# A change to a kernel

A Trainium2 kernel in raw Bass. Each change is traced through the code before it is run; then its result is given, and at the end why.

## The inputs

From the reference program:

~~~python
D_MODEL = 1024
BATCH = 1
SEQ = 512
DEPTH = 1
N_META = 16
HEAD_DIM = 64
SWA_Q_HEADS = D_MODEL // (2 * HEAD_DIM)
SWA_KV_HEADS = max(SWA_Q_HEADS // 4, 1)
SWA_GROUP = SWA_Q_HEADS // SWA_KV_HEADS
FOX_HEADS = D_MODEL // (2 * HEAD_DIM)
SWA_Q_W = SWA_Q_HEADS * HEAD_DIM
SWA_KV_W = SWA_KV_HEADS * HEAD_DIM
FOX_W = FOX_HEADS * HEAD_DIM
D_MIX = SWA_Q_W + FOX_W
OFF_QA = SWA_Q_W
OFF_KA = OFF_QA + SWA_KV_W
OFF_VA = OFF_KA + SWA_KV_W
OFF_QB = OFF_VA + FOX_W
OFF_KB = OFF_QB + FOX_W
OFF_VB = OFF_KB + FOX_W
D_PROJ = OFF_VB + FOX_HEADS
WINDOW = 128
BLOCK = 128
N_BUCKETS = 32
MAX_DISTANCE = 128
D_FF = -(-8 * D_MODEL // (3 * 256)) * 256
EPS = 1e-6
NEG_INF = -1e30
DEPTH_2 = 2
CONF_WIDTH = 512
CONF_KERNEL = 31
SC_WIDTH = 512
SC_KERNEL = 3
MLA_HEADS = 8
QK_NOPE = 64
QK_ROPE = 32
V_HEAD = 64
Q_LORA = 384
KV_LORA = 256
MLA_WIDTH = MLA_HEADS * V_HEAD
ROPE_THETA = 10000.0
Q_BLOCK = 128
N_BRANCH = 3
LN_EPS = 1e-5
RMS_EPS = 1e-6
ADA_SCALE = 0.5
def setup_inputs(seed=0):
    out = dict(first_inputs(seed))
    for name, value in second_inputs(seed + 1).items():
        if name != "x":
            out[name + "_2"] = value
    return out
def setup_inputs(seed=0):
    import zlib
    import numpy as np
    out = dict(_drawn_inputs(seed))
    spreads = {}
    factors = {'sinks': 8.0,
     'b_ada_2': 4.742,
     'conv_a_w_2': 3.335,
     'conv_a_b_2': 8.0,
     'ln_a_g_2': 8.0,
     'ln_a_b_2': 8.0,
     'w_a_out_2': 3.112,
     'q_norm_g_2': 8.0,
     'kv_norm_g_2': 8.0,
     'w_uq_2': 8.0,
     'w_ukv_2': 5.327,
     'w_c_out_2': 5.282}
    for name, (base, spread) in spreads.items():
        noise = np.random.default_rng([zlib.crc32(name.encode()), seed]).standard_normal(out[name].shape)
        drawn = base * np.exp(spread * noise) if base else spread * noise
        out[name] = __import__('jax').numpy.asarray(drawn.astype(out[name].dtype))
    for name, factor in factors.items():
        out[name] = (out[name] * factor).astype(out[name].dtype)
    return out
~~~

## The kernel

This version passes the check below. Parts that the changes do not touch are left out, as marked.

~~~python
import math
from contextlib import ExitStack
import numpy as np
import concourse.bass as bass
from concourse import mybir
ALU = mybir.AluOpType
ACT = mybir.ActivationFunctionType
AX = mybir.AxisListType
F32 = mybir.dt.float32
F32R = mybir.dt.float32r
I32 = mybir.dt.int32
P = 128
T = 512
NM = 16
D = 1024
KD = D // P
DH = 64
HEADS = 8
# ... lines 19 to 50 left out
KEYS = T + 3 * NM
# ... lines 52 to 67 left out
    def __init__(self, eng, sem, base=0):
        self.eng, self.sem, self.base, self.n = eng, sem, base, 0
# ... lines 70 to 89 left out
BATCHES = 2 * HEADS * 2
FOX_BATCHES = BATCHES // 2
S_Q2, S_QA, S_OF, S_OW = 6, 7, 9, 11
Q2_TILES, QA_TILES, OF_TILES = 2, 4, 8
DENSE_STEPS = KD * (Q2_TILES + QA_TILES) + 4 * OF_TILES
# ... lines 95 to 99 left out
def dense_step(i):
    n1 = KD * (Q2_TILES + QA_TILES)
# ... lines 102 to 105 left out
    return Q2_TILES + QA_TILES + t, (i - n1) % 4, 4, S_OF + t // 4, t % 4
# ... lines 107 to 112 left out
def batch_blocks(j):
    first = j // 2 % 2 == 0
    if j < FOX_BATCHES:
        return (0, 3) if first else (1, 2)
    return (0, 1) if first else (2, 3)
def batch_keys(j, b):
    return NM + P * (b + 1 if j < FOX_BATCHES else min(b, 1) + 1)
def batch_columns(j):
    first, second = batch_blocks(j)
    n1, n2 = batch_keys(j, first), batch_keys(j, second)
    c2 = T - (NM + T) // 2 if j < FOX_BATCHES and second == 3 else T
    return ((first, n1, 0, 0), (second, n2, c2, n1))
def batch_turned(j):
    first, second = batch_blocks(j)
# ... lines 127 to 131 left out
def program(nc, a, out):
    ctx = ExitStack()
    with ctx:
        base = (nc.sbuf_base + 31) // 32 * 32
        at = [base]
        def sb_at(name, shape, dt, offset):
            assert offset + 4 * int(np.prod(shape[1:])) <= nc.sbuf_usable_end // 32 * 32, name
            return nc.alloc_sbuf_tensor_at(name, shape, dt, offset=offset)
        def sb(name, shape, dt=F32, offset=None):
            if offset is not None:
                at[0] = offset
            t = sb_at(name, shape, dt, at[0])
            at[0] += (4 * int(np.prod(shape[1:])) + 31) // 32 * 32
            return t
        def sem(name):
            return ctx.enter_context(nc.semaphore(name))
        h = sb("h", [P, KD, T])
        o_xh = at[0]
        Xh1 = sb("Xh1", [P, KD, NM + T], F32R)
        Xh = sb_at("Xh", [P, KD, T], F32R, o_xh)
        o_xl = at[0]
        Xl1 = sb("Xl1", [P, KD, NM + T], F32R)
        Xl = sb_at("Xl", [P, KD, T], F32R, o_xl)
        Xf = sb_at("Xf", [P, KD, T], F32, o_xl)
        o_wlo = at[0]
        w_raw = sb("w_raw", [P, NBUF, SLOT])
        w_lo = sb_at("w_lo", [P, NBUF, SLOT], F32R, o_wlo)
        o_whi = at[0]
        w_hi = sb("w_hi", [P, NBUF, SLOT], F32R)
        ident = sb("ident", [P, P])
        ones = sb("ones", [P, P])
        mask = sb("mask", [P, NM + 384 + P])
        vec1 = sb("vec1", [P, 4 * KD])
        vec2 = sb("vec2", [P, LAYERS, NV2])
        ropec = sb("ropec", [P, 4])
        ada = sb("ada", [P, LAYERS * 24])
        eps = sb("eps", [P, 2])
        pos = sb_at("pos", [P, T], I32, at[0])
        rope_q = sb("rope_q", [P, T])
        o_sq = at[0]
        sq = sb("sq", [P, 2, T])
# ... lines 173 to 178 stand in the diff
        rinv = sb("rinv", [P, 4])
        esink = sb("esink", [P, 4])
        ada_sum = sb("ada_sum", [P, 2])
        rs = sb("rs", [P, NB])
        ri = sb("ri", [P, NB])
        warm = sb("warm", [P, 1])
        rim = sb("rim", [P, 1])
        lnp = sb("lnp", [P, 4, KD])
        bfc = sb("bfc", [P, 1])
        sinkb = sb("sinkb", [P, 8])
        nsink = sb("nsink", [P, 8])
        tab = sb("tab", [33, 8])
# ... lines 191 to 194 left out
        R0 = at[0] = in_phase(at[0])
        o_qb = at[0]
        Qb = sb("Qb", [P, HEADS, T])
        Qa = sb("Qa", [P, 4, T])
        o_kb = at[0]
        Kb = sb("Kb", [P, HEADS, NM + T])
        o_ka = at[0]
        at[0] += 4 * KEYS
        V = sb("V", [P, NB, 640])
        Vm = sb("Vm", [P, 640])
        y1 = sb_at("y1", [P, KD, T], F32, o_qb)
        o_fox = [in_phase(o_kb + 8 * (NM + T) * i) for i in range(4)]
        assert all(o + 8 * T <= o_kb + 8 * (NM + T) * (i + 1) for i, o in enumerate(o_fox))
        fox_h = [sb_at(f"fox_h{i}", [P, T], F32R, o_fox[i]) for i in range(4)]
        fox_l = [sb_at(f"fox_l{i}", [P, T], F32R, o_fox[i] + 4 * T) for i in range(4)]
        oh = [t[:, :] for t in fox_h] + [Xh[:, 4 + i, :] for i in range(4)]
        ol = [t[:, :] for t in fox_l] + [Xl[:, 4 + i, :] for i in range(4)]
        o_b0 = at[0]
        bias0 = sb("bias0", [P, HEADS, NM + P])
        bias1 = sb("bias1", [P, HEADS, NM + 2 * P])
        o_p = at[0]
        Pr = sb("Pr", [P, 2, 2 * NM + 5 * P])
        PT = sb("PT", [P, 2, 5 * P])
        PTm = sb("PTm", [P, 2, 2 * P], offset=o_p + 15040)
        o_end = at[0]
        brow = sb_at("brow", [P, 1, ROW], F32, o_qb)
        tabb_hi = sb("tabb_hi", [33, HEADS, REPS], F32R, offset=o_p)
        o_hot = at[0]
        onehot = sb("onehot", [33, ROW])
        onehot_r = sb_at("onehot_r", [33, ROW], F32R, o_hot)
        tabb_lo = sb("tabb_lo", [33, HEADS, REPS], F32R)
        assert at[0] <= o_end
        cum = sb("cum", [8, NM + T], offset=o_end)
        metaT = sb("metaT", [P, KD, NM])
        accm = sb("accm", [P, NM])
# ... lines 230 to 236 stand in the diff
        act = sb("act", [P, KF, T], offset=R0)
        y = sb("y", [P, KD, T])
        act_h = sb("act_h", [P, 4, T], F32R)
        act_l = sb("act_l", [P, 4, T], F32R)
        ada_w = sb("ada_w", [P, 2, D])
        cact = sb("cact", [P, D])
        sgate = sb_at("sgate", [P, 2, T], F32, R0 + KF * 4 * T + 4 * D)
        ada_prod = sb("ada_prod", [P, D], offset=R0 + KF * 4 * T)
        Q = sb("Q", [P, HEADS, T], offset=R0 + 256)
        K = sb("K", [P, HEADS, T])
        Vc = sb("Vc", [P, NB, T])
        o_pc = at[0]
        Pc = sb("Pc", [P, tri(NB) * P])
        PTc = [sb("PTc0", [P, tri(NB) * P]), sb_at("PTc1", [P, tri(NB) * P], F32, o_sq + 4 * T)]
        o_yc = at[0]
        yc_h = sb("yc_h", [P, KC, T], F32R)
        yc_l = sb("yc_l", [P, KC, T], F32R)
        o_cg = at[0]
        cg = sb("cg", [P, KC, T])
        o_ain = at[0]
        ain = sb("ain", [P, KC, TAPS - 1 + T])
        o_ring = at[0] = in_phase(at[0])
        ag = sb("ag", [P, KC, T])
        Qh, Ql, Kh, Kl = (sb_at(name, [P, T], F32R, o_ring + 4 * T * i)
                          for i, name in enumerate(("Qh", "Ql", "Kh", "Kl")))
# ... lines 262 to 268 left out
        assert at[0] <= o_cg
        cacc = sb("cacc", [P, KC, T], offset=R0)
        o_bx = at[0]
        bx = sb("bx", [P, KC, CB - 1 + T])
        o_yb = at[0] = in_phase(at[0])
        yb_h = sb("yb_h", [P, KC, T], F32R)
        yb_l = sb("yb_l", [P, KC, T], F32R)
        o_m = at[0]
        btmp = sb("btmp", [P, 4, T])
        assert at[0] <= o_yc
        m = sb("m", [P, KD, T], offset=o_m)
        assert at[0] <= o_yc
        gt = sb("gt", [P, 4, T], offset=o_bx)
        assert at[0] <= o_yb
# ... lines 283 to 288 left out
        def bank(b, n=T, p0=0, p1=P, c0=0):
            return ps[p0:p1, b * T + c0:b * T + c0 + n]
# ... lines 291 to 312 left out
        w_lo_done = sem("w_lo_done")
        tile_full = sem("tile_full")
        slot_done = sem("slot_done")
        bank_read = [sem("bank_read0"), sem("bank_read1")]
        sq_ready = sem("sq_ready")
        sq_added = sem("sq_added")
        sum_full = sem("sum_full")
        factor_done = sem("factor_done")
        r_spread = sem("r_spread")
        mean_added = sem("mean_added")
        mean_full = sem("mean_full")
        delta_done = sem("delta_done")
        m_spread = sem("m_spread")
# ... lines 326 to 331 stand in the diff
        x_lo = sem("x_lo")
        rt_done = sem("rt_done")
        t_ready = sem("t_ready")
        hi_done = sem("hi_done")
        lo_done = sem("lo_done")
        dve_own = sem("dve_own")
        act_own = sem("act_own")
        init_done = sem("init_done")
        meta_sq = sem("meta_sq")
        meta_sum = sem("meta_sum")
        meta_full = sem("meta_full")
        meta_rt = sem("meta_rt")
        wf_ready = sem("wf_ready")
# ... lines 345 to 353 left out
        pads_zero = sem("pads_zero")
# ... lines 355 to 361 left out
        s_full = sem("s_full")
# ... lines 363 to 382 left out
        rope_done = sem("rope_done")
# ... lines 384 to 404 left out
        scratch = nc.dram_tensor("bias_scratch", (HEADS, P * ROW + ROW), F32, kind="Internal").ap()
# ... lines 406 to 408 left out
        def _(sp):
            for i in range(4):
                sp.dma_start(h[:, 2 * i:2 * i + 2, :], a["xT"][:, 2 * i:2 * i + 2, :]).then_inc(x_in[i], 16)
                c = slice(i * SLOT // 4, (i + 1) * SLOT // 4)
                sp.dma_start(w_raw[:, 0, c], a["w"][0, :, c]).then_inc(w0_in[i], 16)
            def load(g):
                sp.dma_start(w_raw[:, g % NBUF, :], a["w"][g, :, :]).then_inc(w_landed[g % NBUF], 16)
            for g in range(1, N_SLOTS):
                if g >= NBUF:
                    sp.wait_ge(slot_done, g - NBUF + 1)
                load(g)
            for c in range(2):
                for i in range(4):
                    sp.wait_ge(ln_out, KD * c + 2 * i + 2)
                    sp.dma_start(out[:, 2 * i:2 * i + 2, HC * c:HC * (c + 1)],
                                 h[:, 2 * i:2 * i + 2, HC * c:HC * (c + 1)]).then_inc(out_done, 16)
            sp.wait_ge(out_done, 128)
# ... lines 426 to 432 stand in the diff
            pool.wait_ge(x_in[3], 16)
            for dst, src in ((mask, "mask"), (vec2, "vec2"), (ropec, "ropec")):
                view = dst[:, :, :] if len(dst.shape) == 3 else dst[:, :]
                pool.dma_start(view, a[src]).then_inc(consts_in, 16)
            pool.dma_start(bfc[0:8, :], a["b_forget"].rearrange("(h o) -> h o", o=1)).then_inc(consts_in, 16)
            pool.dma_start(sinkb[:, :], a["sinks"].partition_broadcast(P)).then_inc(consts_in, 16)
            pool.dma_start(pos[:, :], a["positions"].partition_broadcast(P)).then_inc(pos_in, 16)
            def add_up(n, norm, tiles):
                if not (isinstance(norm, int) and norm == 0):
                    pool.wait_ge(consts_in, 16 * N_CONST)
                    pool.wait_ge(sum_full, norm)
                (first, s0, c0), (second, s1, c1) = tiles[:2]
                pool.wait_ge(s0, c0)
                pool.wait_ge(s1, c1)
                nc.gpsimd.tensor_tensor(acc[:, :], first, second, ALU.add).then_inc(sq_added, 2)
                for j, (src, ready, count) in enumerate(tiles[2:]):
# ... lines 449 to 451 left out
            def squares(k0, n, ready):
                return [(sq[:, (k0 + j) % 2, :], sq_ready, ready + (j + 1)) for j in range(n)]
            pool.wait_ge(brow_done, 1)
            for hd in range(HEADS):
# ... lines 456 to 458 left out
            pool.wait_ge(brow_out, 16 * HEADS)
            nc.gpsimd.memset(Qb[DH:P, :, :], 0.0).then_inc(rows_zero, 1)
            def skew(dst, c0, n):
                src = scratch[:, c0:c0 + P * (ROW - 1)].rearrange("h (p r) -> p h r", r=ROW - 1)[:, :, 0:n]
# ... lines 463 to 465 left out
            pool.dma_start(Kb[64:65, :, :], cum[:, :]).then_inc(aug_in, 16)
            pool.dma_start(Qb[65:66, :, :], ncum[:, NM:NM + T]).then_inc(aug_in, 16)
            skew(bias0[:, :, P:P + NM], ROW_W + P - 1 + P, NM)
            skew(bias0[:, :, 0:P], P - 1 + P, P)
            skew(bias1[:, :, P:P + NM], ROW_W + P - 1, NM)
            skew(bias1[:, :, 0:P], P - 1, P)
            skew(bias1[:, :, P + NM:2 * P + NM], P - 1 + P, P)
            pool.wait_ge(r_copied, 1)
            for t in range(Q2_TILES + QA_TILES):
                pool.wait_ge(bank_read[t % 2], Q_READ[t % 2] + t // 2)
                if t < Q2_TILES:
                    q, wide = Qb[0:DH, 4 + 2 * t:6 + 2 * t, :], R[0:DH, :].rearrange("p (e n) -> p e n", e=1)
                    nc.gpsimd.tensor_tensor(q, q, wide.to_broadcast([DH, 2, T]), ALU.mult).then_inc(q_scaled, 1)
# ... lines 479 to 484 stand in the diff
                pool.dma_start(ada_w[:, t % 2, :], a["w_ada"][t, :, :]).then_inc(adaw_in[t % 2], 16)
            for t in range(2):
                load_ada(t)
            for t in range(2, LAYERS * 24):
                pool.wait_ge(ada_done, t)
                load_ada(t)
            for L in range(LAYERS):
                n, norm = SQ1 + SQ2 * L, NORM1 + NORM2 * L
                nsq = SQ1 + SQUARES2 * L
                add_up(n, norm, squares(0, 3, nsq))
                add_up(n + 3, norm + 1, squares(1, 2, nsq + 3))
                pool.wait_ge(aug_in, 32)
# ... lines 497 to 499 left out
                nc.gpsimd.tensor_copy(K[DH:P, :, :], krope[DH:P, 0:1, :].to_broadcast([DH, HEADS, T])
                                      ).then_inc(kpe_spread, 1)
                pool.wait_ge(kpe_spread, L + 1)
                for hd in range(HEADS):
                    pool.wait_ge(qk_hi, HEADS * L + (hd + 1))
                    nc.gpsimd.tensor_tensor(Ql[:, :], Q[:, hd, :], Qh[:, :], ALU.subtract)
                    nc.gpsimd.tensor_tensor(Kl[:, :], K[:, hd, :], Kh[:, :], ALU.subtract).then_inc(qk_split, 1)
# ... lines 507 to 515 left out
        def _(pe):
# ... lines 517 to 530 left out
            def w(g, c0, n=P):
                return w_hi[:, g % NBUF, c0:c0 + n], w_lo[:, g % NBUF, c0:c0 + n]
# ... lines 533 to 550 left out
            def token_sums(norm, n_added, late, b):
# ... lines 552 to 554 left out
                for t in range(NB):
                    last = nc.tensor.matmul(bank(b, 1, c0=t), acc[:, t * P:(t + 1) * P], ones[:, 0:1], start=t == 0,
                                            stop=not late and t == NB - 1)
                for i in late:
                    pe.wait_ge(sq_ready, KD * norm + i + 1)
                    for t in range(NB):
                        last = nc.tensor.matmul(bank(b, 1, c0=t), sq[:, i % 2, t * P:(t + 1) * P], ones[:, 0:1],
                                                start=False, stop=i == KD - 1 and t == NB - 1)
                last.then_inc(sum_full, 1)
            def spread(n, b):
                pe.wait_ge(factor_done, n)
                for t in range(NB):
                    last = nc.tensor.matmul(bank(b, P, c0=P * t), ri[:, t:t + 1].to_broadcast([P, P]), ident[:, :],
                                            start=True, stop=True)
                last.then_inc(r_spread, 1)
            def bias_rows():
# ... lines 571 to 573 left out
                for o_, c in ((bank(4, ROW_W), slice(0, ROW_W)), (bank(5, ROW_M), slice(ROW_W, ROW))):
# ... lines 575 to 578 left out
            def joined(k, half, cut=HALF):
                c = slice(cut, NM + T) if half else slice(0, cut)
# ... lines 581 to 598 left out
            for k in range(KD):
# ... lines 600 to 608 left out
                if k == 2:
                    pe.wait_ge(meta_sum, 1)
                    nc.tensor.matmul(bank(B_O, NM), ones[:, :], accm[:, :], start=True, stop=True)
                    nc.tensor.matmul(bank(B_O, 1, 0, NM, c0=32), accm[:, :], ones[:, 0:1], start=True, stop=True
# ... lines 613 to 625 left out
            for t in range(NB):
                nc.tensor.transpose(bank(4, P, c0=P * t), va[:, NM + t * P:NM + (t + 1) * P], ident[:, :])
# ... lines 628 to 634 left out
            for g in (3, 4):
                split_ready(g)
                for t in range(NB):
                    if g == 3 and t % 2 == 0:
                        pe.wait_ge(bank_read[t // 2], fills.f[t // 2].val())
                    for kk in range(4):
                        k = 4 * (g - 3) + kk
                        whi, wlo = w(g, kk * T, T)
                        c = slice(NM + t * P, NM + (t + 1) * P)
# ... lines 644 to 659 left out
                          ).then_inc(tile_full if j == 0 else slot_done, 1)
            def buffer(j, c0, n, p1=P):
                return ps[0:p1, 2 * T * (1 + j % 2) + c0:2 * T * (1 + j % 2) + c0 + n]
            def fox_scores(j):
                hd = batch_head(j)
                for b, n, c0, _ in batch_columns(j):
                    q = Qb[:, hd, b * P:(b + 1) * P]
                    if b == 3:
                        nc.tensor.matmul(buffer(j, c0, HALF), q, Kb[:, hd, 0:HALF], start=True, stop=True)
                        last = nc.tensor.matmul(buffer(j, T, HALF), q, Kb[:, hd, HALF:n], start=True, stop=True)
                    else:
                        last = nc.tensor.matmul(buffer(j, c0, n), q, Kb[:, hd, 0:n], start=True, stop=True)
                return last
# ... lines 673 to 681 stand in the diff
                    pe.wait_ge(pt_done, j - 1)
                if j == 4:
                    pe.wait_ge(bank_read[1], q1_fill)
                if j == FOX_BATCHES // 2:
                    for b in range(2):
                        pe.wait_ge(bank_read[b], q2_fills[b])
                    pe.wait_ge(q_scaled, Q2_TILES)
# ... lines 689 to 695 stand in the diff
                units = batch_columns(j)
                for i, (_, _, _, r0) in enumerate(units):
                    r0 += 0 if j < FOX_BATCHES else P
                    nc.tensor.transpose(buffer(j, P * i, P, NM), Pr[:, j % 2, r0:r0 + NM], ident[:, :])
                r0_of = {b: r0 for b, _, _, r0 in units}
                for m_, (b, k) in enumerate(batch_turned(j)):
                    kk = k if j < FOX_BATCHES else k - max(b - 1, 0)
                    c = r0_of[b] + P * kk + (NM if j < FOX_BATCHES or kk else 0)
                    last = nc.tensor.transpose(buffer(j, 2 * P + P * m_, P), Pr[:, j % 2, c:c + P], ident[:, :])
                last.then_inc(t_full, 1)
            def values(j):
                if j % 4 == 1 and j >= 8:
                    pe.wait_ge(o_lo, j // 4 - 1)
                pe.wait_ge(pt_done, j + 1)
                first, second = batch_blocks(j)
# ... lines 711 to 714 left out
                for e in range(2):
                    hd = batch_head(j - 1 + e)
                    cols = slice(P + DH * hd, P + DH * (hd + 1)) if hd < HEADS else slice(DH * e, DH * (e + 1))
                    head = bank(B_O + j // 4 % 2, T, DH * e, DH * (e + 1)).rearrange("p (b q) -> p b q", b=NB)
                    both = head[:, first:second + 1:second - first, :]
                    heads.append((cols, head, both))
                for e, (cols, head, both) in enumerate(heads):
                    nc.tensor.matmul(both, Vm[:, cols], pair(PTm[:, e, :]), start=True, stop=False)
                m_ = 0
                while m_ < len(turned):
                    b, k = turned[m_]
                    n = 2 if m_ + 1 < len(turned) and turned[m_ + 1][1] == k else 1
                    c = slice(P * m_, P * (m_ + n))
                    m_ += n
                    for e, (cols, head, both) in enumerate(heads):
# ... lines 730 to 737 left out
            def dense(until):
                nonlocal done
                for i in range(done, until):
# ... lines 741 to 747 left out
                    else:
                        if tile == Q2_TILES + QA_TILES:
                            pe.wait_ge(o_lo, k + 1)
                        whi, wlo = w(g, k * T + j * P)
                        xh, xl = oh[k], ol[k]
                    last = mm3(bank(tile % 2), whi, wlo, xh, xl, k == 0, k == n - 1)
                    if k == n - 1:
                        last.then_inc(slot_done if j == (1 if g < S_OF else 3) else tile_full, 1)
                done = until
            def window_step(k, tiles):
                pe.wait_ge(o_lo, 4 + k + 1)
                for j in tiles:
                    if k == 0 and j < 2:
                        wait_fill(fills, j)
                    whi, wlo = w(S_OW, k * T + j * P)
# ... lines 763 to 769 stand in the diff
            pe.wait_ge(bank_read[0], fills.f[0].val())
            q1_fill = fills.f[1].val()
            scores(0)
            scores(1)
            dense(dense_until(-1))
            for j in range(BATCHES):
                transposes(j)
                dense(dense_until(j))
                if j + 2 < BATCHES:
                    scores(j + 2)
                if j == BATCHES - 1:
                    split_ready(S_OW)
                    window_step(0, (0, 1))
# ... lines 783 to 841 left out
            def down_slot(q):
# ... lines 843 to 857 left out
                else:
                    pe.wait_ge(al_done, 2 * q + 2)
                    for c in range(2):
                        cs = slice(HC * c, HC * (c + 1))
# ... lines 862 to 874 left out
            def down_sums(c, b):
# ... lines 876 to 879 left out
                for i, src in enumerate((acc[:, :], sq[:, 0, :], sq[:, 1, :])):
                    if i:
                        pe.wait_ge(sq_ready, n + (KD - 2 + i))
                    for t in range(2):
                        last = nc.tensor.matmul(bank(b, 1, c0=t), src[:, HC * c + t * P:HC * c + (t + 1) * P],
                                                ones[:, 0:1], start=i == 0 and t == 0, stop=i == 2 and t == 1)
                last.then_inc(sum_full, 1)
            def down_spread(c, b):
                pe.wait_ge(factor_done, 4 + c)
                for t in range(2):
                    last = nc.tensor.matmul(bank(b, P, c0=P * t), ri[:, 2 * c + t:2 * c + t + 1].to_broadcast([P, P]),
# ... lines 891 to 898 left out
            def block_sums(b, src, c, start, stop=False):
                for t in range(2):
                    last = nc.tensor.matmul(bank(b, 1, c0=t), src[:, HC * c + t * P:HC * c + (t + 1) * P], ones[:, 0:1],
# ... lines 902 to 926 left out
            def block_spread(b, col, c):
                for t in range(2):
                    last = nc.tensor.matmul(bank(b, P, c0=P * t), col[:, 2 * c + t:2 * c + t + 1].to_broadcast([P, P]),
# ... lines 930 to 937 left out
            for L in range(LAYERS):
# ... lines 939 to 948 left out
                for c in range(2):
                    cs = slice(HC * c, HC * (c + 1))
                    for k in range(KD):
# ... lines 952 to 965 left out
                        for i in range(4):
# ... lines 967 to 969 left out
                            last = mm3(bank(2 + i, HC, c0=HC * c), whi, wlo, Xh[:, k, cs], Xl[:, k, cs],
# ... lines 971 to 1012 left out
                U0 = NB * HEADS * L
# ... lines 1014 to 1020 left out
                for hd in range(HEADS):
                    for b in range(NB):
                        if hd:
                            pe.wait_ge(pt2_done, U0 + (NB * (hd - 1) + b + 1))
                        rows, keys = slice(b * P, (b + 1) * P), slice(0, P * (b + 1))
                        if b == 0:
                            last = nc.tensor.matmul(bank(2, P), Q[:, hd, rows], K[:, hd, keys], start=True, stop=True)
                        else:
                            if b == 1:
                                pe.wait_ge(qk_split, HEADS * L + (hd + 1))
# ... lines 1031 to 1034 left out
                    for b in range(NB):
                        pe.wait_ge(p2_done, U0 + (NB * hd + b + 1))
                        for k in range(b + 1):
                            last = nc.tensor.transpose(bank(2 + b, P, c0=P * k),
# ... lines 1039 to 1046 left out
                    for b in range(NB):
                        for k in range(b + 1):
                            for e in range(2):
                                last = nc.tensor.matmul(bank(B_O, P, DH * e, DH * (e + 1), c0=P * b),
                                                        Vc[:, k, DH * (hd - 1 + e):DH * (hd + e)],
# ... lines 1052 to 1054 left out
                for s in range(L_A + HEADS, L_M):
# ... lines 1056 to 1066 left out
                for br, (yh, yl) in enumerate(((yc_h, yc_l), (yb_h, yb_l))):
# ... lines 1068 to 1093 left out
                for c in range(2):
                    cs = slice(HC * c, HC * (c + 1))
                    for j in range(2):
                        wait_fill(fills, j)
                        for k in range(KD):
# ... lines 1099 to 1108 left out
                            last = mm3(bank(j, HC, c0=HC * c), whi, wlo, Xh[:, k, cs], Xl[:, k, cs], k == 0, k == KD - 1)
# ... lines 1110 to 1117 left out
        def _(sc):
            def act_(o_, i_, f, **kw):
                return nc.scalar.activation(o_, i_, f, **kw)
            def slot_hi(g, part=None):
# ... lines 1122 to 1129 left out
                c = slice(0, SLOT) if part is None else slice(part * SLOT // 4, (part + 1) * SLOT // 4)
                last = act_(w_hi[:, g % NBUF, c], w_raw[:, g % NBUF, c], ACT.Copy)
# ... lines 1132 to 1139 left out
            def hi(dst, n, k, src=None):
                sc.wait_ge(t_ready, n + 1)
                act_(dst, tmp[:, k % 2, :] if src is None else src, ACT.Copy).then_inc(hi_done, 1)
# ... lines 1143 to 1155 left out
            def bias_rows():
                sc.wait_ge(brow_full, 1)
                act_(brow[:, 0, 0:ROW_W], bank(4, ROW_W), ACT.Copy)
                act_(brow[:, 0, ROW_W:ROW], bank(5, ROW_M), ACT.Copy).then_inc(brow_done, 1)
# ... lines 1160 to 1167 left out
            act_(Xh1[:, :, 0:NM], mg, ACT.Copy).then_inc(meta_hi, 1)
# ... lines 1169 to 1172 left out
            for q in range(4):
# ... lines 1174 to 1178 left out
                if q == 2:
                    sc.wait_ge(wf_in, 16)
                    act_(wf_hi[:, :, :], wf[:, :, :], ACT.Copy).then_inc(wf_ready, 1)
            sc.wait_ge(meta_full, 1)
            act_(rim[0:NM, :], bank(B_O, 1, 0, NM, c0=32), ACT.Sqrt, bias=eps[0:NM, 0:1])
# ... lines 1184 to 1190 left out
            act_(R[:, :], bank(5), ACT.Copy).then_inc(r_copied, 1)
            tf.add(8)
            bias_rows()
            sc.wait_ge(logits_read, 1)
            sc.wait_ge(consts_in, 16 * N_CONST)
            act_(fx[:, :], fx[:, :], ACT.Identity, bias=bfc[0:8, :]).then_inc(act_own, 1)
            sc.wait_ge(act_own, 1)
            act_(cum[:, :], fx[:, :], ACT.Abs).then_inc(act_own, 1)
            sc.wait_ge(act_own, 2)
            act_(cum[:, :], cum[:, :], ACT.Exp, scale=-1.0).then_inc(act_own, 1)
            sc.wait_ge(act_own, 3)
            act_(cum[:, :], cum[:, :], ACT.Ln, bias=ones[0:8, 0:1]).then_inc(f_log, 1)
            slot_hi(3)
            slot_hi(4)
# ... lines 1205 to 1210 stand in the diff
            slot_hi(6)
            slot_hi(7)
            def exps(j):
                k0 = 2 * (j % 2)
                base = 2 * T * (1 + j % 2)
                sc.wait_ge(max_done, j + 1)
                if j >= 2:
                    sc.wait_ge(t_full, j - 1)
                if j >= FOX_BATCHES:
                    i = batch_head(j) - HEADS
                    hs = i // 2 + 4 * (i % 2)
                    act_(esink[:, k0:k0 + 2], nmax[:, k0:k0 + 2], ACT.Exp, bias=sinkb[:, hs:hs + 1]
                         ).then_inc(sink_done, 1)
                for i, (_, n, c0, r0) in enumerate(batch_columns(j)):
                    act_(Pr[:, j % 2, r0:r0 + n], ps[:, base + c0:base + c0 + n], ACT.Exp, scale=-1.0,
                         bias=nmax[:, k0 + i:k0 + i + 1], accum_out=rsum[:, k0 + i:k0 + i + 1]).then_inc(exp_done, 1)
            def turned_copy(j):
# ... lines 1228 to 1232 left out
                act_(PT[:, j % 2, 0:n], ps[:, c + 2 * P:c + 2 * P + n], ACT.Copy)
                act_(PTm[0:NM, j % 2, :], ps[0:NM, c:c + 2 * P], ACT.Copy).then_inc(pt_done, 1)
            def out_hi(i):
# ... lines 1236 to 1238 left out
                act_(oh[i], bank(B_O + i % 2), ACT.Copy).then_inc(o_hi, 1)
            def dense_read(t):
                last = t % 2 == 1 if t < Q2_TILES + QA_TILES else (t - Q2_TILES - QA_TILES) % 4 == 3
                g = S_Q2 + t // 2 if t < Q2_TILES + QA_TILES else S_OF + (t - Q2_TILES - QA_TILES) // 4
                full(tf, g, last)
                if t < Q2_TILES:
                    for e in range(2):
                        r_ = act_(Qb[0:DH, 4 + 2 * t + e, :], bank(t % 2, T, DH * e, DH * (e + 1)), ACT.Copy, scale=-0.125)
                    r_.then_inc(bank_read[t % 2], 1)
                elif t < Q2_TILES + QA_TILES:
                    act_(Qa[:, t - Q2_TILES, :], bank(t % 2), ACT.Copy, scale=-0.125).then_inc(bank_read[t % 2], 1)
                else:
                    act_(y1[:, t - Q2_TILES - QA_TILES, :], bank(t % 2), ACT.Copy).then_inc(bank_read[t % 2], 1)
# ... lines 1252 to 1288 left out
            act_(R[:, :], bank(B_O), ACT.Copy).then_inc(r_copied, 1)
            sc.wait_ge(c_in, 16)
            act_(cact[:, :], cact[:, :], ACT.Silu).then_inc(cact_done, 1)
            def down_hi(q):
                if q >= 2:
                    sc.wait_ge(slot_done, q + (S_DOWN - 1))
                for kk in range(2):
                    act_(act_h[:, 2 * (q % 2) + kk, :], act[:, 2 * q + kk, :], ACT.Copy).then_inc(ah_done, 1)
# ... lines 1297 to 1312 left out
            def down_square(j, c):
                cs = slice(HC * c, HC * (c + 1))
# ... lines 1315 to 1326 left out
            def down_y(j):
                act_(y[:, j, :], bank(j), ACT.Copy).then_inc(even_y, 1)
# ... lines 1329 to 1331 left out
            def down_x(j, c):
                cs = slice(HC * c, HC * (c + 1))
# ... lines 1334 to 1366 left out
            for L in range(LAYERS):
# ... lines 1368 to 1376 left out
                for k in range(5):
# ... lines 1378 to 1382 left out
                    act_(lat[:, k, :], bank(LAT_BANK[k]), ACT.Copy).then_inc(bank_read[k % 2], 1)
# ... lines 1384 to 1390 left out
                act_(krope[96:P, 0, :], krope[64:96, 0, :], ACT.Copy).then_inc(kpe_both, 1)
# ... lines 1392 to 1403 left out
                U0 = NB * HEADS * L
                def qk_round(hd):
# ... lines 1406 to 1410 left out
                    act_(Qh[:, :], Q[:, hd, :], ACT.Copy)
                    act_(Kh[:, :], K[:, hd, :], ACT.Copy).then_inc(qk_hi, 1)
                for j in range(4):
                    full(tf, G + L_UKV, False)
                    for e in range(2):
                        last = act_(K[0:DH, 2 * j + e, :], bank(j, T, DH * e, DH * (e + 1)), ACT.Copy,
# ... lines 1417 to 1420 left out
                def a_tile(i, j):
                    if j == 0:
# ... lines 1423 to 1425 left out
                        act_(sig, bank(0), ACT.Sigmoid if i < 4 else ACT.Copy).then_inc(bank_read[0], 1)
                for t in range(NB):
                    full(tf, G + L_UKV, t == NB - 1)
                    act_(Vc[:, t, :], bank(VC_BANK[t]), ACT.Copy).then_inc(bank_read[t % 2], 1)
                    if t == 1:
                        next_hi(L_A + 1)
                for hd in range(HEADS):
# ... lines 1433 to 1439 left out
                    if hd + 1 < HEADS:
                        qk_round(hd + 1)
                    a_tile(hd, 0)
                    for b in range(NB):
                        sc.wait_ge(t2_full, U0 + (NB * hd + b + 1))
                        if b == 0 and hd and hd % 2 == 0:
                            sc.wait_ge(pv2_done, HEADS // 2 * L + hd // 2)
                        act_(PTc[hd % 2][:, P * tri(b):P * tri(b + 1)], bank(2 + b, P * (b + 1)), ACT.Copy
# ... lines 1448 to 1465 left out
                def scale_h(j):
                    if L == 0:
                        act_(h[:, j, :], h[:, j, :], ACT.Copy, scale=DEEPNORM_ALPHA).then_inc(h_scaled, 1)
# ... lines 1469 to 1507 left out
                for s in range(2):
                    next_hi(L_M + 17 + s)
                    tf.add(3)
                    for j in range(4 * s, 4 * s + 4):
                        sc.wait_ge(t_ready, split0 + (KD + 17 + j + 1))
                        act_(Xh[:, j, :], m[:, j, :], ACT.Copy).then_inc(hi_done, 1)
# ... lines 1514 to 1522 left out
                def half_square(j, c):
                    cs = slice(HC * c, HC * (c + 1))
# ... lines 1525 to 1530 left out
                def half_x(j, c):
                    cs = slice(HC * c, HC * (c + 1))
# ... lines 1533 to 1574 left out
        def _(ve):
            own = Chain(ve, dve_own)
            def tt(o_, a_, b_, op):
                return nc.vector.tensor_tensor(o_, a_, b_, op)
# ... lines 1579 to 1583 left out
            def slot_lo(g, part=None):
# ... lines 1585 to 1587 left out
                c = slice(0, SLOT) if part is None else slice(part * SLOT // 4, (part + 1) * SLOT // 4)
                last = tt(w_lo[:, g % NBUF, c], w_raw[:, g % NBUF, c], w_hi[:, g % NBUF, c], ALU.subtract)
                last.then_inc(w_lo_done, 4 if part is None else 1)
            def rest(n, k, xh, xl, src=None):
                ve.wait_ge(hi_done, n + 1)
                tt(xl, tmp[:, k % 2, :] if src is None else src, xh, ALU.subtract).then_inc(lo_done, 1)
            def split(items, n0, k0):
                for i, (pre, _, _) in enumerate(items):
                    if not (isinstance(n0, int) and n0 + i < 2):
                        ve.wait_ge(lo_done, n0 + (i - 1))
                    pre(tmp[:, (k0 + i) % 2, :]).then_inc(t_ready, 1)
                    if i:
                        rest(n0 + (i - 1), k0 + i - 1, items[i - 1][1], items[i - 1][2])
                rest(n0 + (len(items) - 1), k0 + len(items) - 1, items[-1][1], items[-1][2])
# ... lines 1602 to 1630 left out
            tt(Xl1[:, :, 0:NM], mg, Xh1[:, :, 0:NM], ALU.subtract)
            def raw_lo(j):
                ve.wait_ge(hi_done, j + 1)
                c = slice(NM, NM + T)
                stt(Xl1[:, j, c], h[:, j, :], vec1[:, j:j + 1], Xh1[:, j, c], ALU.mult, ALU.subtract
# ... lines 1636 to 1654 left out
            tt(wf_lo[:, :, :], wf[:, :, :], wf_hi[:, :, :], ALU.subtract).then_inc(wf_split, 1)
# ... lines 1656 to 1664 left out
            nc.vector.tensor_copy(onehot_r[:, :], onehot[:, :])
            wide = ntab[:, :].rearrange("p (h i) -> p h i", i=1).to_broadcast([33, HEADS, REPS])
            own.link(nc.vector.tensor_copy(tabb_hi[:, :, :], wide))
            tt(tabb_lo[:, :, :], wide, tabb_hi[:, :, :], ALU.subtract).then_inc(tabb_done, 1)
            ve.wait_ge(r_copied, 1)
            ve.wait_ge(slot_done, 1)
            n = NM + HC
            tt(va[:, 0:n], bank(2, n), R1[:, 0:n], ALU.mult).then_inc(bank_read[1], 1)
            tt(va[:, n:NM + T], bank(3, HC), R1[:, n:NM + T], ALU.mult).then_inc(va_copied, 1)
            full(tf, 0, False)
            for kv in range(2):
                r = slice(DH * kv, DH * (kv + 1))
                def blocks(x, w_):
# ... lines 1678 to 1684 stand in the diff
                last = tt(blocks(rest_, P + NM)[:, :, NM:NM + P], blocks(bank(1, HC, r.start, r.stop), P),
                          blocks(R[r, HC:T], P), ALU.mult)
            last.then_inc(bank_read[0], 1)
            ve.wait_ge(logits_full, 1)
            tt(fx[:, 0:HALF], bank(B_O, HALF, 0, 8), R1[0:8, 0:HALF], ALU.mult)
            tt(fx[:, HALF:2 * HALF], bank(B_ST, HALF, 0, 8), R1[0:8, HALF:2 * HALF], ALU.mult).then_inc(logits_read, 1)
            def keys_read(s, j):
                full(tf, s, j == 1)
                for e in range(2):
                    hd, r = 4 * (s - 1) + 2 * j + e, slice(DH * e, DH * (e + 1))
                    for half in range(2):
                        c = slice(HALF * half, HALF * (half + 1))
                        last = tt(Kb[0:DH, hd, c], bank(2 * j + half, HALF, r.start, r.stop), R1[r, c], ALU.mult)
                last.then_inc(bank_read[j], 1)
            def queries_read(j):
                full(tf, 5, j == 1)
                for e in range(2):
                    r = slice(DH * e, DH * (e + 1))
# ... lines 1703 to 1709 stand in the diff
            ts(nsink[:, :], sinkb[:, :], -1.0, None, ALU.mult).then_inc(nsink_done, 1)
            slot_lo(2)
            nc.vector.memset(Kb[64:66, :, :], 1.0)
            keys_read(1, 0)
            keys_read(1, 1)
            slot_lo(3)
            keys_read(2, 0)
            ve.wait_ge(f_log, 1)
            own.link(stt(fx[:, :], fx[:, :], 0.0, cum[:, :], ALU.min, ALU.subtract))
            every = ones[0:8, 0:1].to_broadcast([8, NM + T])
            nc.vector.tensor_tensor_scan(cum[:, :], every, fx[:, :], 0.0, ALU.mult, ALU.add).then_inc(cum_done, 1)
            ve.wait_ge(cum_done, 1)
            ts(ncum[:, :], cum[:, :], -1.0, None, ALU.mult).then_inc(cum_done, 1)
# ... lines 1723 to 1729 left out
            own.link(ts(cnt, cnt, ROUND, None, ALU.add))
            own.link(ts(cnt, cnt, -ROUND, None, ALU.add))
            for part in (TWO_PI_1, TWO_PI_2, TWO_PI_3):
                own.link(stt(ang, cnt, -part, ang, ALU.mult, ALU.add))
            own.link(ts(ang, ang, ropec[:, 2:3], 3.1415925, ALU.add, ALU.min))
            ts(ang, ang, -3.1415925, None, ALU.max).then_inc(ang_done, 1)
            slot_lo(5)
            ve.wait_ge(rows_zero, 1)
            nc.vector.memset(Qb[64:66, :, :], 1.0).then_inc(rows_out, 1)
            for t in range(NB):
                full(tf, 4, False)
                ts(V[:, t, P:P + T], bank(t), ri[:, t:t + 1], None, ALU.mult).then_inc(v_read, 1)
# ... lines 1742 to 1747 stand in the diff
            queries_read(1)
            tf.add((Q2_TILES + QA_TILES) // 2)
            def maxima(j):
                k0 = 2 * (j % 2)
                base = 2 * T * (1 + j % 2)
                ve.wait_ge(s_full, j + 1)
                for i, (b, n, c0, _) in enumerate(batch_columns(j)):
                    if j < FOX_BATCHES:
                        add, first = mask[:, 384 - P * b:384 - P * b + n], 3e38
                    else:
                        hd = batch_head(j) - HEADS
                        hs = hd // 2 + 4 * (hd % 2)
                        add, first = (bias1 if b else bias0)[:, hs, :], nsink[:, hs:hs + 1]
                    s = ps[:, base + c0:base + c0 + n]
                    last = nc.vector.tensor_tensor_reduce(s, s, add, 1.0, first, ALU.add, ALU.min,
                                                          nmax[:, k0 + i:k0 + i + 1])
                last.then_inc(max_done, 1)
            def normed(j):
                k0 = 2 * (j % 2)
                k = slice(k0, k0 + 2)
# ... lines 1768 to 1772 left out
                for i, (_, n, _, r0) in enumerate(batch_columns(j)):
                    c = slice(k0 + i, k0 + i + 1)
# ... lines 1775 to 1780 left out
            def out_lo(i):
                ve.wait_ge(o_hi, i + 1)
                tt(ol[i], bank(B_O + i % 2), oh[i], ALU.subtract).then_inc(o_lo, 1)
# ... lines 1784 to 1818 left out
            def raw_rest(j):
                ve.wait_ge(hi_done, KD + j + 1)
                stt(Xl[:, j, :], h[:, j, :], vec1[:, 2 * KD + j:2 * KD + j + 1], Xh[:, j, :], ALU.mult, ALU.subtract
# ... lines 1822 to 1853 left out
            def down_lo(q):
                for kk in range(2):
                    ve.wait_ge(ah_done, 2 * q + kk + 1)
                    r = 2 * (q % 2) + kk
                    tt(act_l[:, r, :], act[:, 2 * q + kk, :], act_h[:, r, :], ALU.subtract).then_inc(al_done, 1)
# ... lines 1859 to 1893 left out
            def x_rest(n, j, cs):
                ve.wait_ge(x_hi, n + 1)
                tt(Xl[:, j, cs], Xf[:, j, cs], Xh[:, j, cs], ALU.subtract).then_inc(x_lo, 1)
            def down_add(j, c):
                cs, n = slice(HC * c, HC * (c + 1)), KD * (3 + c)
# ... lines 1899 to 1908 left out
            def second_half(j):
# ... lines 1910 to 1912 left out
                cs = slice(HC, T)
                tt(y[:, j, cs], bank(j, HC), y[:, j, cs], ALU.add).then_inc(bank_read[j] if j < 2 else late_y, 1)
            def down_roots(c):
                two = slice(2 * c, 2 * c + 2)
                ve.wait_ge(rt_done, 4 + c)
                nc.vector.reciprocal(ri[:, two], rs[:, two]).then_inc(factor_done, 1)
            def down_x(j, c):
                cs = slice(HC * c, HC * (c + 1))
# ... lines 1921 to 1926 left out
            def down_rest(j, c):
                x_rest(KD * c + j, j, slice(HC * c, HC * (c + 1)))
# ... lines 1929 to 1976 left out
            for L in range(LAYERS):
# ... lines 1978 to 2019 left out
                U0 = NB * HEADS * L
# ... lines 2021 to 2033 left out
                def gate_c(i):
                    ve.wait_ge(pv2_done, HEADS // 2 * L + (i + 1))
# ... lines 2036 to 2053 left out
                for hd in range(HEADS):
# ... lines 2055 to 2192 left out
                def half_tile(j, c):
                    cs = slice(HC * c, HC * (c + 1))
                    full(tf, G + (L_WO + 3), j == KD - 1 and c == 1)
                    ve.wait_ge(h_scaled, KD * L + (j + 1))
                    stt(h[:, j, cs], bank(j % 2, HC, c0=HC * c), ada_col(16 + j), h[:, j, cs], ALU.mult, ALU.add
                        ).then_inc(bank_read[j % 2], 1)
                    bf.take(j % 2)
                def half_delta(c):
                    two = slice(2 * c, 2 * c + 2)
# ... lines 2202 to 2205 left out
                def half_var(c):
                    two = slice(2 * c, 2 * c + 2)
                    ve.wait_ge(sum_full, nsum + 6 + c)
                    tt(var[:, two], bank(sum_banks(L, c)[1], 2), var[:, two], ALU.subtract).then_inc(var_done, 1)
                def half_root(c):
                    two = slice(2 * c, 2 * c + 2)
# ... lines 2212 to 2214 left out
                def half_sub(j, c):
                    cs = slice(HC * c, HC * (c + 1))
# ... lines 2217 to 2219 left out
                    centred[j, c] = own.mark(tt(h[:, j, cs], h[:, j, cs], bank(spread_banks(L, c)[0], HC), ALU.subtract))
                def half_x(j, c):
                    cs = slice(HC * c, HC * (c + 1))
# ... lines 2223 to 2227 left out
                def half_rest(j, c):
                    x_rest(2 * KD * (L + 1) + (KD * c + j), j, slice(HC * c, HC * (c + 1)))
# ... lines 2230 to 2328 left out
def _slot(*parts):
    flat = [np.concatenate(tiles, axis=2).reshape(P, -1) for tiles in parts]
    flat = np.concatenate(flat, axis=1)
    return np.pad(flat, ((0, 0), (0, SLOT - flat.shape[1])))
def _stream(x):
# ... lines 2334 to 2348 left out
    heads = [np.concatenate([r(DH * i, DH), r(DH * (4 + i), DH)]) for i in range(4)]
# ... lines 2350 to 2353 left out
        for half in range(2):
# ... lines 2355 to 2360 left out
    for l in range(LAYERS):
# ... lines 2362 to 2377 left out
        nope = [_tile(ukv, np.concatenate([r(256 * i, DH), r(256 * i + 128, DH)])) for i in range(4)]
        v = _tile(ukv, np.concatenate([r(128 * hd + DH, DH) for hd in range(8)]))
# ... lines 2380 to 2399 left out
        for half in range(2):
# ... lines 2401 to 2442 left out
~~~

## The check

Each version is built for the chip and then run in the instruction-level simulator with its race detector on. The run must end, and the outputs must be finite and agree with the reference within bounds. A version can fail by a data race, a semaphore race, a deadlock, NaN or inf, wrong values, a read of memory that it has not written, or a refusal by the build. The simulator fills memory that was never written with NaN and refuses most reads of bytes that still belong to an earlier tile.

## Change 1, to the kernel above

~~~diff
--- before.py
+++ after.py
@@ -173,6 +173,7 @@
         acc = sb("acc", [P, T])
         R1 = sb("R1", [P, NM + T])
         Rm, R = R1[:, 0:NM], R1[:, NM:NM + T]
+        o_tmp = at[0]
         tmp = sb("tmp", [P, 2, T])
         nmax = sb("nmax", [P, 4])
         rsum = sb("rsum", [P, 4])
@@ -230,7 +231,10 @@
         wf = sb("wf", [P, KD, 8])
         wf_hi = sb("wf_hi", [P, KD, 8], F32R)
         wf_lo = sb("wf_lo", [P, KD, 8], F32R)
-        Ka = [sb_at("Ka0", [P, KEYS], F32, o_ka), sb("Ka1", [P, KEYS])]
+        Ka = sb_at("Ka", [P, KEYS], F32, o_ka)
+        Qs = sb_at("Qs", [P, HEADS, T], F32R, o_qb)
+        Kh2 = sb_at("Kh2", [P, 2, KEYS], F32R, o_sq)
+        Kl2 = [sb_at("Kl2_0", [P, KEYS], F32R, o_tmp), sb("Kl2_1", [P, KEYS], F32R)]
         fx = sb("fx", [8, NM + T], offset=o_p + 10816)
         ncum = sb("ncum", [8, NM + T], offset=o_p + 10816 + 2112)
         sqm = sb_at("sqm", [P, KD, NM], F32, o_p + 10816)
@@ -326,6 +330,10 @@
         var_done = sem("var_done")
         r_copied = sem("r_copied")
         q_scaled = sem("q_scaled")
+        q_hi = sem("q_hi")
+        q_split = sem("q_split")
+        k_hi = sem("k_hi")
+        k_split = sem("k_split")
         sgate_done = sem("sgate_done")
         x_norm = sem("x_norm")
         x_hi = sem("x_hi")
@@ -426,7 +434,7 @@
         @block.gpsimd
         def _(pool):
             pool.dma_start(ident[:, :], a["ident"]).then_inc(first_in, 16)
-            for i, pad in enumerate((Vm[:, :], PTm[:, :, :], Ka[0][DH:P, :], Ka[1][0:DH, :], Kb[DH:P, :, :])):
+            for i, pad in enumerate((Vm[:, :], PTm[:, :, :], Kb[DH:P, :, :])):
                 if i:
                     pool.wait_ge(pads_zero, i)
                 nc.gpsimd.memset(pad, 0.0).then_inc(pads_zero, 1)
@@ -479,6 +487,15 @@
                 else:
                     q = Qa[:, t - Q2_TILES, :]
                     nc.gpsimd.tensor_tensor(q, q, R, ALU.mult).then_inc(q_scaled, 1)
+                    i = t - Q2_TILES
+                    pool.wait_ge(q_scaled, t + 1)
+                    pool.wait_ge(s_full, 4 * (i + 1))
+                    for kv in range(2):
+                        own_, other = slice(DH * kv, DH * (kv + 1)), slice(DH * (1 - kv), DH * (2 - kv))
+                        nc.gpsimd.tensor_copy(Qs[own_, 2 * i + kv, :], Qa[own_, i, :]).then_inc(q_hi, 1)
+                        pool.wait_ge(q_hi, 2 * i + kv + 1)
+                        nc.gpsimd.tensor_tensor(Qs[other, 2 * i + kv, :], Qa[own_, i, :], Qs[own_, 2 * i + kv, :],
+                                                ALU.subtract).then_inc(q_split, 1)
             pool.wait_ge(slot_done, S_OW + 1)
             pool.dma_start(cact[:, :], a["c"].partition_broadcast(P)).then_inc(c_in, 16)
             def load_ada(t):
@@ -673,9 +690,10 @@
             def swa_scores(j):
                 i, kv = (j - FOX_BATCHES) // 4, j % 2
                 for b, n, c0, _ in batch_columns(j):
-                    q = Qa[:, i, b * P:(b + 1) * P]
+                    q = Qs[:, 2 * i + kv, b * P:(b + 1) * P]
                     k0 = (P + NM) * max(b - 1, 0)
-                    last = nc.tensor.matmul(buffer(j, c0, n), q, Ka[kv][:, k0:k0 + n], start=True, stop=True)
+                    nc.tensor.matmul(buffer(j, c0, n), q, Kh2[:, kv, k0:k0 + n], start=True, stop=False)
+                    last = nc.tensor.matmul(buffer(j, c0, n), q, Kl2[kv][:, k0:k0 + n], start=False, stop=True)
                 return last
             def scores(j):
                 if j >= 2:
@@ -689,7 +707,8 @@
                 if j >= FOX_BATCHES and j % 4 == 0:
                     i = (j - FOX_BATCHES) // 4
                     pe.wait_ge(bank_read[i % 2], qa_fills[i])
-                    pe.wait_ge(q_scaled, Q2_TILES + i + 1)
+                    pe.wait_ge(k_split, 1)
+                    pe.wait_ge(q_split, 2 * (i + 1))
                 (fox_scores if j < FOX_BATCHES else swa_scores)(j).then_inc(s_full, 1)
             def transposes(j):
                 pe.wait_ge(p_done, j + 1)
@@ -763,7 +782,7 @@
                     last = mm3(bank(j), whi, wlo, oh[4 + k], ol[4 + k], k == 0, k == 3)
                     if k == 3:
                         last.then_inc(slot_done if j == 3 else tile_full, 1)
-            pe.wait_ge(pads_zero, 5)
+            pe.wait_ge(pads_zero, 3)
             pe.wait_ge(cum_done, 2)
             pe.wait_ge(aug_in, 32)
             pe.wait_ge(v_read, 1 + NB)
@@ -1205,6 +1224,11 @@
             slot_hi(5)
             sc.wait_ge(ang_done, 1)
             act_(rope_q[:, :], sq[:, 0, :], ACT.Sin).then_inc(rope_done, 1)
+            sc.wait_ge(bank_read[0], 1)
+            sc.wait_ge(rope_done, 1)
+            for kv in range(2):
+                for half in range(2):
+                    act_(Kh2[DH * half:DH * (half + 1), kv, :], Ka[DH * kv:DH * (kv + 1), :], ACT.Copy).then_inc(k_hi, 1)
             sc.wait_ge(slot_done, 5)
             sc.wait_ge(factor_done, 1)
             act_(Vm[0:NM, P:P + T], bank(4, T, 0, NM), ACT.Identity, scale=rim[0:NM, 0:1]).then_inc(bank_read[0], 1)
@@ -1678,7 +1702,7 @@
                     return x.rearrange("p (b n) -> p b n", n=w_)
                 def thrice(x):
                     return x.rearrange("p (b n) -> p b n", b=1).to_broadcast([DH, 3, NM])
-                first, rest_ = Ka[kv][r, 0:3 * (P + NM)], Ka[kv][r, KEYS - 2 * (P + NM):KEYS]
+                first, rest_ = Ka[r, 0:3 * (P + NM)], Ka[r, KEYS - 2 * (P + NM):KEYS]
                 tt(blocks(first, P + NM)[:, :, P:P + NM], thrice(bank(0, NM, r.start, r.stop)), thrice(Rm[r, :]), ALU.mult)
                 tt(blocks(first, P + NM)[:, 0:2, 0:P], blocks(bank(0, HC, r.start, r.stop, NM), P),
                    blocks(R[r, 0:HC], P), ALU.mult)
@@ -1703,7 +1727,7 @@
                     last = stt(Qb[0:DH, 2 * j + e, :], bank(j, T, r.start, r.stop), -0.125, R[r, :], ALU.mult, ALU.mult)
                 last.then_inc(bank_read[j], 1)
             ve.wait_ge(va_turned, 1)
-            ve.wait_ge(pads_zero, 5)
+            ve.wait_ge(pads_zero, 3)
             nc.vector.tensor_copy(V[:, :, 0:P], bank(4).rearrange("p (k q) -> p k q", k=NB))
             nc.vector.tensor_copy(Vm[0:NM, 0:P], bank(5, P, 0, NM)).then_inc(v_read, 1)
             ve.wait_ge(consts_in, 16 * N_CONST)
@@ -1742,6 +1766,12 @@
             ve.wait_ge(rope_done, 1)
             own.link(ts(rope_q[:, :], rope_q[:, :], ropec[:, 3:4], None, ALU.mult))
             nc.vector.memset(rope_q[0:DH, :], 1.0).then_inc(ada_done, 1)
+            ve.wait_ge(k_hi, 4)
+            for kv in range(2):
+                r = slice(DH * kv, DH * (kv + 1))
+                for half in range(2):
+                    last = tt(Kl2[kv][DH * half:DH * (half + 1), :], Ka[r, :], Kh2[r, kv, :], ALU.subtract)
+            last.then_inc(k_split, 1)
             slot_lo(6)
             queries_read(0)
             slot_lo(7)
~~~

### Trace

**1. The hunks.**
- `o_tmp` names the offset of `tmp`.
- One `Ka` holds both kv halves. New F32R aliases: `Qs` at `o_qb`, `Kh2` at `o_sq`, `Kl2[0]` at `o_tmp`. `Kl2_1` takes the place of `Ka1`.
- New semaphores: `q_hi`, `q_split`, `k_hi`, `k_split`.
- Pool memsets 3 pads instead of 5.
- Pool splits `Qa[:, i]` into `Qs[:, 2i+kv]`.
- `swa_scores` issues two accumulating matmuls per block.
- PE waits on `k_split` and `q_split` instead of `q_scaled`.
- PE waits for `pads_zero` 3.
- ACT makes four copies from `Ka` to `Kh2`.
- DVE writes `Ka[r, ...]`.
- DVE waits for `pads_zero` 3.
- DVE makes four subtractions into `Kl2`.

**2. Pads and space.** Three memsets give `pads_zero` = 3, and both printed waits read 3. `KEYS` = 560, and `Kl2_1` has the 2240 bytes that `Ka1` had, so the allocation does not grow.

**3. Is `Ka` written in full without its pads?** `first` is 0:432 and `rest_` is 272:560, both in blocks of 144. Meta columns land at 128:144, 272:288 and 416:432. Keys land at 0:128, 144:272, 288:416 and 432:560. That covers 0:560, on rows 0:64 for kv 0 and 64:128 for kv 1. No hole remains.

**4. `Kh2`.** It takes 2 × 560 × 4 = 4480 bytes. `sq` has 4096, so 384 bytes fall into `acc`. `R1` begins at 6144 and is untouched.
- The Sin reads `sq[:, 0, :]` just before on the same engine, and `sc.wait_ge(rope_done, 1)` closes that.
- DVE's angle writes end at `ang_done`, which ACT has already awaited.
- The waits of that chain are partly left out.
- For `Ka`, ACT waits for `bank_read[0]` ≥ 1. The first printed increment sits on the last `Ka` write. ACT's own increment (`Vm`) comes after the wait, so only DVE can meet it.

**5. `Kl2`.** `ve.wait_ge(k_hi, 4)` covers all four copies and, through step 4, DVE's own `Ka` writes. Both inputs start at `r.start`, so the two SBUF inputs share a quadrant. Both halves of both tensors are written, and `k_split` sits on the last. The 2240 bytes fit in the 4096 of `tmp`. No printed attention code names `tmp`.

**6. Arithmetic.** For kv 0, `Qs` holds hi on rows 0:64 and lo on rows 64:128. For kv 1 it is the reverse. `Kh2[:, kv]` holds k-hi on both halves and `Kl2[kv]` holds k-lo on both. The two matmuls sum to (qh+ql)(kh+kl), which is the old product. Batch 16 has blocks (0, 1) with n = 144 at column 0 and n = 272 at column T. Batch 31 has blocks (2, 3) with k0 = 144 and 288, ending at 560. The two groups lie in different banks and each opens with `start=True`, so no written-bits are shared.

**7. Pool split.** `q_scaled` ≥ t+1 orders the multiply before the copy, and `q_hi` ≥ 2i+kv+1 orders the copy before the subtraction. The Trainium skill, "GPSIMD Engine Reference", warns that consecutive Pool instructions are no barrier between cores. These waits supply one. The subtraction reads rows `own_` and writes rows `other`, 64 partitions away. That page says `tensor_tensor` works on each core's native 16 partitions, yet it also describes a Pool instruction reading what another core wrote. It states no refusal, so this stays an open risk at build.

**8. `Qs` over `Qb`.** `batch_head` is left out. In `swa_scores`, i = (j−16)//4 and kv = j%2, and `exps` uses `hs = i // 2 + 4 * (i % 2)`. Both agree with head 2·(j//4) + j%2. Heads 2i and 2i+1 are then last read by batch 4i+3, and `s_full` ≥ 4(i+1) covers it: 4, 8, 12, 16. The Trainium skill, "TensorE: Matmul & The Clock Gate", states that matmuls end in program order, so the increment on `last` suffices.

**9. A cycle?** `scores(8)` needs `q_scaled` 2, which t = 0, 1 give before any new wait. `scores(16)` needs `q_split` 2, hence `s_full` 4. `scores(28)` needs `q_split` 8, hence `s_full` 16. `k_split` needs `rope_done` and `bank_read[0]`. Every wait points backwards.

**10. `y1` over `Qs`.** `y1 = sb_at("y1", [P, KD, T], F32, o_qb)` has the bytes of `Qs`, slice for slice: `y1[:, n]` is `Qs[:, n]`. ACT writes it in `dense_read`: `act_(y1[:, t - Q2_TILES - QA_TILES, :], bank(t % 2), ACT.Copy)`. Before the change these bytes were dead after batch 15. Now `swa_scores` reads them up to batch 31. Is each `y1` write ordered after the last read of its slice?

PE's loop runs `transposes(j)`, `dense(dense_until(j))`, `scores(j + 2)`. The last reads are:
- Slice 0 is read by `scores(18)`, issued at trip 16, after that trip's dense call.
- Slice 1 is read by `scores(19)` at trip 17.
- Slice 2 is read by `scores(22)` at trip 20.
- Slice 6 is read by `scores(30)` at trip 28.
- Slice 7 is read by `scores(31)` at trip 29.

The only printed guard of the write is `full(tf, g, last)`, the completion of the dense tile. It orders the write after the read only if tile 2i completes at trip 17+4i or later and tile 2i+1 at trip 18+4i or later. For the last two tiles this means trips 29 and 30.

The printed lower bound is weaker. `pe.wait_ge(o_lo, k + 1)` in the first of these tiles holds them back only until the fourth fox output, after batch 15. From above, `window_step(0, (0, 1))` at trip 31 takes banks 0 and 1 behind `wait_fill`, so all eight tiles must be done by then. The safe band is narrow. Two steps a trip from trip 16 stay inside it, while three steps a trip from trip 17 finish tile 2 at trip 20, ahead of `scores(22)`. `dense_until` and ACT's placement of `dense_read` are left out. The diff adds no wait on `s_full` to `dense_read`, and none on `q_split` against Pool's write of the same slice. On the printed lines this pair of accesses is unordered.

**11. Weighing.** Steps 2 to 6, 8 and 9 close, step 4 in part on waits that are left out. The partition shift of step 7 would be met first, at build, but no stated rule forbids it. Step 10 leaves ACT's write of `y1[:, n]` against PE's read of `Qs[:, n]` with no printed order. The change lengthens the life of those bytes by sixteen batches, and the dense schedule was laid out while they were free. A slow enough schedule would close the gap and the version would pass. The forecast is a data race on the bytes at `o_qb`.

Verdict before the run: it fails with a data race (chance of passing: 40 in 100).

### Result

The version failed with a data race.

~~~text
RaceCondition: Serialization hazard (Pool instruction with Q7 core 0 reading SBUF partitions 64-79 then Pool instruction with Q7 core 4 reading SBUF partitions 64-79): the earlier instruction is Pool instruction #38 and engine Pool is only synchronized with Pool instructions through #37 when the current instruction issues; two Q7 cores both reading, or both writing, the same 16 SBUF partitions at the same time can corrupt data and hang the Pool engine (seen on trn2 hardware). Make the Pool engine wait for the earlier instruction's completion before it issues the current one.
Earlier instruction:
I-503 :  PL TensorTensor wait:S[q_hi]>=2 out=[dt.float32r@Qs_118_set+512:[[4096, 64], [1, 512]]] in=[dt.float32@Qa_88_set+131072:[[2048, 64], [1, 512]], dt.float32r@Qs_118_set+262656:[[4096, 64], [1, 512]]] op=AluOpType.subtract  update:S[q_split]++1
Current instruction:
I-505 :  PL TensorTensor wait:S[bank_read1]>=6 out=[dt.float32@Qa_88_set+512:[[2048, 128], [1, 512]]] in=[dt.float32@Qa_88_set+512:[[2048, 128], [1, 512]], dt.float32@R1_70_set+16:[[528, 128], [1, 512]]] op=AluOpType.mult  update:S[q_scaled]++1
~~~

## Trying a fix

Step 7 counted cores from partition 0. Both lines of the message are Pool's. The earlier one, #38, waits for `q_hi` 2: it is the subtraction with i = 0, kv = 1. Its `Qa` offset 131072 is 64 rows of 2048, so it reads partitions 64-127, and cores are counted from that start: core 0 has 64-79. The current one, `Qa` offset 512, is the multiply of t = 3 over 128 partitions, where core 4 has 64-79. Pool has seen only #37, the copy that `q_hi` covers; `bank_read[1]` and `s_full` say nothing about #38. The change put half-height instructions between full-height multiplies without this wait. Pool must wait for `q_split` 2(i+1). Placed after the kv loop, the wait also shields the full-height `add_up` that follows i = 3.

~~~diff
--- before.py
+++ after.py
@@ -497,4 +497,5 @@
                         nc.gpsimd.tensor_tensor(Qs[other, 2 * i + kv, :], Qa[own_, i, :], Qs[own_, 2 * i + kv, :],
                                                 ALU.subtract).then_inc(q_split, 1)
+                    pool.wait_ge(q_split, 2 * (i + 1))
             pool.wait_ge(slot_done, S_OW + 1)
             pool.dma_start(cact[:, :], a["c"].partition_broadcast(P)).then_inc(c_in, 16)
~~~

Each i adds two to `q_split`, so the wait covers both subtractions before a full-height instruction. Within one i all half-height operands give core 0 the first 16 rows of their half, so they agree. Pool waits only for its own earlier work, so no cycle arises. The open risk is step 10: `y1` over `Qs`. An even spread of the 80 dense steps over 32 trips finishes each tile late enough, but `dense_until` is left out. Chance of passing: 70 in 100.

The patched version passed the check.

The run confirms the cause; not run on a chip. The patch cures the fault: from i = 0 to 2 each wait closes the gap, and it gives up the overlap of a subtraction with the next multiply. For i = 3 the wait is likely redundant before `add_up`: PE's wait for `q_split` 8 and Pool's `slot_done` wait seem to order that already. The "even spread" rested on left-out lines.

## Why change 1 failed

The message supplies the deciding rule: two Q7 cores must not both read, or both write, the same 16 partitions at once, even where the instructions share no bytes. The Trainium skill, "GPSIMD Engine Reference", gives the mechanism: a core starts the next instruction once its own share is done. Before the change, the printed operands of this loop all started at partition 0, so each core kept its partitions.

By the message, the chip can suffer corrupt data or a Pool hang; not run here.

The trace in hindsight. The trace reached the right outcome by a wrong cause. Step 10 decided it, on `y1` overwriting `Qs`, and rested on left-out lines (`dense_until`, the placement of `dense_read`). The patched version leaves those lines unchanged and the detector accepts them, so step 11's "data race on the bytes at `o_qb`" is false. Its claim that with a slow enough schedule "the version would pass" is false too: the patched version has the same dense schedule in the code, and the failing version still failed.

Step 7 saw the 64-partition shift but said of the missing barrier "These waits supply one"; they cover multiply to copy and copy to subtraction, while nothing follows the subtraction. Its build doubt is settled: the shifted operand builds and simulates. Step 8 took `batch_head` from other lines, and step 4 leaned on left-out waits; the patched version raises no race at either.

To carry over. When a change lets two Pool compute instructions give the same 16 partitions to different Q7 cores, as operands that start on different partitions can, and both read or both write those partitions, check that Pool waits for the earlier one's completion before it issues the later one, even where the two share no bytes.
